# Final phase of the expert value sum: order of the last two V tiles across the four output parts, and the hand-off to the closing adds and stores

A Trainium2 kernel in raw Bass, reviewed for correctness before it was run.

## The reference

~~~python
import math
import jax, jax.numpy as jnp
from jax import lax
import numpy as np
D_MODEL = 1024
BATCH = 1
SEQ = 256
DEPTH = 1
HEAD_DIM = 64
NSA_HEADS = 8
NSA_GROUPS = 2
NSA_HPG = NSA_HEADS // NSA_GROUPS
CMP_LEN = 32
CMP_STRIDE = 16
CMP_HIDDEN = 256
SEL_BLOCK = 64
SEL_TOPN = 16
WINDOW = 512
SB_HEADS = 8
Q_BLOCK = 128
ROPE_THETA = 10000.0
PEER_HEADS = 8
PEER_NKEYS = 128
PEER_N_EXPERTS = PEER_NKEYS * PEER_NKEYS
PEER_QDIM = 256
PEER_TOPK = 16
PEER_CHUNK = 128
EPS = 1e-6
NEG = -1e30
NSA_W = NSA_HEADS * HEAD_DIM
KV_W = NSA_GROUPS * HEAD_DIM
SB_W = SB_HEADS * HEAD_DIM
IN_WIDTH = NSA_W + 6 * KV_W + 3 * NSA_HEADS + 3 * SB_W + 2 * D_MODEL
kernel_name = "hybrid_nsa_stickbreaking_peer_block"
def rms_norm(x, g):
    xf = x.astype(jnp.float32)
    return xf * lax.rsqrt(jnp.mean(xf * xf, axis=-1, keepdims=True) + EPS) * g.astype(jnp.float32)
def rope(x, pos):
    half = HEAD_DIM // 2
    freqs = ROPE_THETA ** (-jnp.arange(half, dtype=jnp.float32) / half)
    ang = pos.astype(jnp.float32)[:, None] * freqs[None, :]
    cos, sin = jnp.cos(ang), jnp.sin(ang)
    x1, x2 = x[..., :half], x[..., half:]
    return jnp.concatenate([x1 * cos - x2 * sin, x2 * cos + x1 * sin], axis=-1)
def compress(tok, pos_emb, w1, w2):
    s = tok.shape[2]
    nc = (s - CMP_LEN) // CMP_STRIDE + 1
    idx = jnp.arange(nc)[:, None] * CMP_STRIDE + jnp.arange(CMP_LEN)[None, :]
    blocks = tok[:, :, idx] + pos_emb.astype(jnp.float32)
    flat = blocks.reshape(blocks.shape[0], blocks.shape[1], nc, CMP_LEN * HEAD_DIM)
    return jax.nn.gelu(flat @ w1) @ w2
def token_mixers(xn, w_in, q_norm_g, k_norm_g, cmp_pos_k, cmp_pos_v, cmp_k_w1, cmp_k_w2,
                 cmp_v_w1, cmp_v_w2, w_branch_nsa, w_branch_sb, w_out):
    b, s, _ = xn.shape
    scale = 1.0 / math.sqrt(HEAD_DIM)
    pos = jnp.arange(s)
    proj = xn @ w_in
    c0 = NSA_W
    c1 = c0 + 6 * KV_W
    c2 = c1 + 3 * NSA_HEADS
    c3 = c2 + 3 * SB_W
    q_n, kv_n, g_n, qkv_sb, br_g = jnp.split(proj, [c0, c1, c2, c3], axis=-1)
    q = q_n.reshape(b, s, NSA_GROUPS, NSA_HPG, HEAD_DIM).transpose(0, 2, 3, 1, 4)
    q = rope(rms_norm(q, q_norm_g), pos)
    kv = kv_n.reshape(b, s, 6, NSA_GROUPS, HEAD_DIM).transpose(2, 0, 3, 1, 4)
    k_c, v_c, k_s, v_s, k_w, v_w = kv[0], kv[1], kv[2], kv[3], kv[4], kv[5]
    nc = (s - CMP_LEN) // CMP_STRIDE + 1
    cmp_end = jnp.arange(nc) * CMP_STRIDE + CMP_LEN - 1
    kc = rope(rms_norm(compress(k_c, cmp_pos_k, cmp_k_w1, cmp_k_w2), k_norm_g[0]), cmp_end)
    vc = compress(v_c, cmp_pos_v, cmp_v_w1, cmp_v_w2)
    k_s = rope(rms_norm(k_s, k_norm_g[1]), pos)
    k_w = rope(rms_norm(k_w, k_norm_g[2]), pos)
    ns = s // SEL_BLOCK
    n_sel = min(SEL_TOPN, ns)
    ks_blocks = k_s.reshape(b, NSA_GROUPS, ns, SEL_BLOCK, HEAD_DIM)
    vs_blocks = v_s.reshape(b, NSA_GROUPS, ns, SEL_BLOCK, HEAD_DIM)
    pad = ((0, 0), (0, 0), (WINDOW, 0), (0, 0))
    kw_pad = jnp.pad(k_w, pad)
    vw_pad = jnp.pad(v_w, pad)
    g_nsa = jax.nn.sigmoid(g_n.reshape(b, s, 3, NSA_GROUPS, NSA_HPG).transpose(2, 0, 3, 4, 1))
    c_start = jnp.arange(nc) * CMP_STRIDE
    j_start = jnp.arange(ns) * SEL_BLOCK
    overlap = jnp.clip(jnp.minimum(c_start[:, None] + CMP_LEN, j_start[None, :] + SEL_BLOCK)
                       - jnp.maximum(c_start[:, None], j_start[None, :]), 0).astype(jnp.float32) / CMP_LEN
    bi = jnp.arange(b)[:, None, None, None]
    gi = jnp.arange(NSA_GROUPS)[None, :, None, None]
    blk = jnp.arange(ns)
    sb = qkv_sb.reshape(b, s, 3, SB_HEADS, HEAD_DIM).transpose(2, 0, 3, 1, 4)
    q_sb, k_sb, v_sb = sb[0], sb[1], sb[2]
    def block_fn(bidx):
        t0 = bidx * Q_BLOCK
        t = t0 + jnp.arange(Q_BLOCK)
        qb = lax.dynamic_slice_in_dim(q, t0, Q_BLOCK, axis=3)
        sc = jnp.einsum('bghtd,bgcd->bghtc', qb, kc) * scale
        cmask = cmp_end[None, :] <= t[:, None]
        has_c = (t >= CMP_LEN - 1).astype(jnp.float32)[:, None]
        pc = jax.nn.softmax(jnp.where(cmask, sc, NEG), axis=-1) * has_c
        o_cmp = jnp.einsum('bghtc,bgcd->bghtd', pc, vc)
        imp = jnp.einsum('bghtc,cj->bgtj', pc, overlap)
        cur = t // SEL_BLOCK
        forced = (blk[None, :] == 0) | (blk[None, :] == cur[:, None]) | (blk[None, :] == cur[:, None] - 1)
        valid = blk[None, :] * SEL_BLOCK <= t[:, None]
        score = jnp.where(forced, 1e4, jnp.where(valid, imp, -1e4))
        _, sel = lax.top_k(score, n_sel)
        ks_g = ks_blocks[bi, gi, sel]
        vs_g = vs_blocks[bi, gi, sel]
        ss = jnp.einsum('bghtd,bgtnld->bghtnl', qb, ks_g) * scale
        spos = sel[..., None] * SEL_BLOCK + jnp.arange(SEL_BLOCK)
        smask = spos <= t[None, None, :, None, None]
        ps = jax.nn.softmax(jnp.where(smask[:, :, None], ss, NEG), axis=(-2, -1))
        o_sel = jnp.einsum('bghtnl,bgtnld->bghtd', ps, vs_g)
        kwb = lax.dynamic_slice_in_dim(kw_pad, t0, WINDOW + Q_BLOCK, axis=2)
        vwb = lax.dynamic_slice_in_dim(vw_pad, t0, WINDOW + Q_BLOCK, axis=2)
        wpos = t0 - WINDOW + jnp.arange(WINDOW + Q_BLOCK)
        wmask = (wpos[None, :] >= 0) & (wpos[None, :] <= t[:, None]) & (wpos[None, :] > t[:, None] - WINDOW)
        sw = jnp.einsum('bghtd,bgkd->bghtk', qb, kwb) * scale
        pw = jax.nn.softmax(jnp.where(wmask, sw, NEG), axis=-1)
        o_win = jnp.einsum('bghtk,bgkd->bghtd', pw, vwb)
        gb = lax.dynamic_slice_in_dim(g_nsa, t0, Q_BLOCK, axis=4)[..., None]
        o_nsa = gb[0] * o_cmp + gb[1] * o_sel + gb[2] * o_win
        qsb = lax.dynamic_slice_in_dim(q_sb, t0, Q_BLOCK, axis=2)
        z = jnp.einsum('bhtd,bhsd->bhts', qsb, k_sb) * scale
        m = pos[None, :] < t[:, None]
        l1m = jnp.where(m, jax.nn.log_sigmoid(-z), 0.0)
        after = lax.cumsum(l1m, axis=3, reverse=True) - l1m
        a_w = jnp.where(m, jnp.exp(jax.nn.log_sigmoid(z) + after), 0.0)
        o_sb = jnp.einsum('bhts,bhsd->bhtd', a_w, v_sb)
        return o_nsa, o_sb
    o_nsa_all, o_sb_all = lax.map(block_fn, jnp.arange(s // Q_BLOCK))
    o_nsa = o_nsa_all.transpose(1, 0, 4, 2, 3, 5).reshape(b, s, NSA_W)
    o_sb = o_sb_all.transpose(1, 0, 3, 2, 4).reshape(b, s, SB_W)
    gate_a, gate_b = jnp.split(jax.nn.sigmoid(br_g), 2, axis=-1)
    merged = gate_a * (o_nsa @ w_branch_nsa) + gate_b * (o_sb @ w_branch_sb)
    return merged @ w_out
def peer(xn, wq, subkeys, u, v):
    d = xn.shape[-1]
    tokens = xn.reshape(-1, PEER_CHUNK, d)
    def chunk_fn(xc):
        q = (xc @ wq).reshape(PEER_CHUNK, PEER_HEADS, 2, PEER_QDIM // 2)
        sc = jnp.einsum('thpd,pkd->thpk', q, subkeys)
        sv, si = lax.top_k(sc, PEER_TOPK)
        cand = sv[:, :, 0, :, None] + sv[:, :, 1, None, :]
        cv, ci = lax.top_k(cand.reshape(PEER_CHUNK, PEER_HEADS, PEER_TOPK * PEER_TOPK), PEER_TOPK)
        i1 = jnp.take_along_axis(si[:, :, 0], ci // PEER_TOPK, axis=-1)
        i2 = jnp.take_along_axis(si[:, :, 1], ci % PEER_TOPK, axis=-1)
        e = i1 * PEER_NKEYS + i2
        g = jax.nn.softmax(cv.astype(jnp.float32), axis=-1)
        act = jax.nn.gelu(jnp.einsum('td,thkd->thk', xc, u[e]))
        return jnp.einsum('thk,thkd->td', g * act, v[e])
    return lax.map(chunk_fn, tokens).reshape(xn.shape)
def setup_inputs(seed: int = 0) -> dict:
    key = jax.random.key(seed)
    ks = jax.random.split(key, 20)
    f = jnp.float32
    nrm = lambda k, shape, sc: jax.random.normal(k, shape, f) * sc
    L = DEPTH
    return {
        "x": nrm(ks[0], (BATCH, SEQ, D_MODEL), 1.0),
        "norm1_g": 1.0 + nrm(ks[1], (L, D_MODEL), 0.02),
        "w_in": nrm(ks[2], (L, D_MODEL, IN_WIDTH), D_MODEL ** -0.5),
        "q_norm_g": 1.0 + nrm(ks[3], (L, HEAD_DIM), 0.02),
        "k_norm_g": 1.0 + nrm(ks[4], (L, 3, HEAD_DIM), 0.02),
        "cmp_pos_k": nrm(ks[5], (L, CMP_LEN, HEAD_DIM), 0.1),
        "cmp_pos_v": nrm(ks[6], (L, CMP_LEN, HEAD_DIM), 0.1),
        "cmp_k_w1": nrm(ks[7], (L, CMP_LEN * HEAD_DIM, CMP_HIDDEN), (CMP_LEN * HEAD_DIM) ** -0.5),
        "cmp_k_w2": nrm(ks[8], (L, CMP_HIDDEN, HEAD_DIM), CMP_HIDDEN ** -0.5),
        "cmp_v_w1": nrm(ks[9], (L, CMP_LEN * HEAD_DIM, CMP_HIDDEN), (CMP_LEN * HEAD_DIM) ** -0.5),
        "cmp_v_w2": nrm(ks[10], (L, CMP_HIDDEN, HEAD_DIM), CMP_HIDDEN ** -0.5),
        "w_branch_nsa": nrm(ks[11], (L, NSA_W, D_MODEL), NSA_W ** -0.5),
        "w_branch_sb": nrm(ks[12], (L, SB_W, D_MODEL), SB_W ** -0.5),
        "w_out": nrm(ks[13], (L, D_MODEL, D_MODEL), D_MODEL ** -0.5),
        "norm2_g": 1.0 + nrm(ks[14], (L, D_MODEL), 0.02),
        "peer_w_query": nrm(ks[15], (L, D_MODEL, PEER_HEADS * PEER_QDIM), D_MODEL ** -0.5),
        "peer_subkeys": nrm(ks[16], (L, 2, PEER_NKEYS, PEER_QDIM // 2), (PEER_QDIM // 2) ** -0.5),
        "peer_u": nrm(ks[17], (L, PEER_N_EXPERTS, D_MODEL), D_MODEL ** -0.5),
        "peer_v": nrm(ks[18], (L, PEER_N_EXPERTS, D_MODEL), 0.5),
    }
def reference(x, norm1_g, w_in, q_norm_g, k_norm_g, cmp_pos_k, cmp_pos_v, cmp_k_w1, cmp_k_w2,
              cmp_v_w1, cmp_v_w2, w_branch_nsa, w_branch_sb, w_out, norm2_g, peer_w_query,
              peer_subkeys, peer_u, peer_v):
    h = x.astype(jnp.float32)
    for l in range(DEPTH):
        xn = rms_norm(h, norm1_g[l])
        h = h + token_mixers(xn, w_in[l], q_norm_g[l], k_norm_g[l], cmp_pos_k[l], cmp_pos_v[l],
                             cmp_k_w1[l], cmp_k_w2[l], cmp_v_w1[l], cmp_v_w2[l],
                             w_branch_nsa[l], w_branch_sb[l], w_out[l])
        hn = rms_norm(h, norm2_g[l])
        h = h + peer(hn, peer_w_query[l], peer_subkeys[l], peer_u[l], peer_v[l])
    return h.astype(x.dtype)
_drawn_inputs = setup_inputs
def setup_inputs(seed=0):
    import zlib
    import numpy as np
    out = dict(_drawn_inputs(seed))
    spreads = {}
    factors = {'q_norm_g': 4.612, 'k_norm_g': 5.526, 'cmp_pos_k': 2.995}
    for name, (base, spread) in spreads.items():
        noise = np.random.default_rng([zlib.crc32(name.encode()), seed]).standard_normal(out[name].shape)
        drawn = base * np.exp(spread * noise) if base else spread * noise
        out[name] = __import__('jax').numpy.asarray(drawn.astype(out[name].dtype))
    for name, factor in factors.items():
        out[name] = (out[name] * factor).astype(out[name].dtype)
    return out
~~~

## The kernel before

This version passed the check below.

Parts that the change does not touch are left out, as marked.

~~~python
from contextlib import ExitStack
import numpy as np
import concourse.bass as bass
from concourse import mybir
F32 = mybir.dt.float32
F32R = mybir.dt.float32r
U32 = mybir.dt.uint32
ALU = mybir.AluOpType
ACT = mybir.ActivationFunctionType
AXX = mybir.AxisListType.X
P = 128
D = 1024
T = 256
TB = T // P
KT = D // P
HD = 64
NH = 8
NG = 2
NC_ = (T - 32) // 16 + 1
CL = 32
CH = 256
TOPK = 16
NK = 128
NBLK = 128
EPS = 1e-6
NEG = -1e30
SCALE = 0.125
T_KC, T_VC = 0, 1
T_KV, T_Q = (2, 3, 5, 7), (10, 12, 14, 16)
T_W1 = (4, 6, 8, 9, 11, 13, 15, 17)
T_QSB, T_KSB = 18, 22
T_VSB = 26
T_GATE = 30
T_BR = 46
T_WQ = 62
N_PRE = 78
N_ALL = N_PRE + 2 * NBLK
RING = 4
SPLIT = 3
UNROLL = 12
WARM = 3
ROUTER = 62
NGRP = T // 4
HALF = NBLK // 2
EARLY = 7
TILES_KEYS, TILES_PAIRS = 14, 25
TILES_NUMBERS = ROUTER - 2 - TILES_KEYS - TILES_PAIRS
PARAMS = dict(g2=8, qg=64, kgc=64, kgs=128, posk=16, posv=16, w2k=128, w2v=128, subk=256, gw=192)
CONSTS = dict(cos=128, sin=128, cosc=64, sinc=64, tri=128, ones=128, mask=384 + 2 * NC_, msb=384, hasc=1, fold=32)
KEPT = dict(ident=128, iota=128, iota16=16, g1=8)
# ... lines 51 to 56 left out
PAR, NPAR = offsets(PARAMS)
CST, NCST = offsets(CONSTS)
KEP, NKEP = offsets(KEPT)
def build(nc, x_d, wpre_d, u_d, v_d, par_d, cst_d, kep_d, out_d):
    with ExitStack() as ctx:
        def sb(name, shape, dt=F32):
            return ctx.enter_context(nc.sbuf_tensor(name, shape, dt))
        def sem(name):
            return ctx.enter_context(nc.semaphore(name))
        bank = [ctx.enter_context(nc.psum_tensor(f"bank{i}", [P, 512], F32)) for i in range(8)]
        u_bank = (bank[4], bank[5], bank[3])
        big = sb("big", [P, NBLK * T])
        raw = sb("raw", [P, RING, 1024])
        hi = sb("hi", [P, SPLIT, 1024], F32R)
        lo = sb("lo", [P, SPLIT, 1024], F32R)
        xhi = sb("xhi", [P, 8, T], F32R)
        xlo = sb("xlo", [P, 8, T], F32R)
        auxh = sb("auxh", [P, SPLIT * T], F32R)
        auxl = sb("auxl", [P, SPLIT * T], F32R)
        kep = sb("kep", [P, NKEP])
        eT = sb("eT", [P, 3, T])
        gw2 = sb("gw2", [P, T, 2], F32R)
        same = sb("same", [P, 2, 4, HALF])
        oneA = sb("oneA", [P, 2, 4, 2, HALF], F32R)
        gsum = sb("gsum", [P, HALF, 4])
        oneB = sb("oneB", [P, 2, 4, P], F32R)
        flatA, flatB = (oneA[:, :, :, :, :].rearrange("p q t r k -> p (q t r k)"),
                        oneB[:, :, :, :].rearrange("p q t k -> p (q t k)"))
        flatG = gw2[:, :, :].rearrange("p t r -> p (t r)")
        ohi = [flat[:, z * T:(z + 1) * T] for flat, n in ((flatB, 4), (auxh, 3), (flatG, 1)) for z in range(n)]
        olo = [flat[:, z * T:(z + 1) * T] for flat, n in ((flatA, 4), (auxl, 3)) for z in range(n)] + [flatG[:, T:2 * T]]
        out_parts = ((0, 4, flatB, flatA), (4, 3, auxh[:, :], auxl[:, :]), (7, 1, flatG[:, 0:T], flatG[:, T:2 * T]))
        mixh, mixl = xhi[:, 0:2, :], xlo[:, 0:2, :]
        pieces = [flat[:, z * T:(z + 1) * T] for flat, n in (
            (flatB, 4), (flatA, 4), (auxh, 3), (auxl, 3), (gw2[:, :, :].rearrange("p t r -> p (t r)"), 2)) for z in range(n)]
        xqh, xql = pieces[:KT], pieces[KT:]
        gwh, gwl = (gw2[:, :, :].rearrange("p t r -> p (t r)")[:, z * 192:(z + 1) * 192] for z in range(2))
        at = [0]
        def carve(n, start=None):
            if start is not None:
                at[0] = start
            a = at[0]
            at[0] += n
            assert at[0] <= NBLK * T
            return big[:, a:a + n]
        h = carve(TB * D).rearrange("p (b d) -> p b d", b=TB)
        par = carve(NPAR)
        cst = carve(NCST)
        def pv(k):
            a, n = PAR[k]
            return par[:, a:a + n]
        def cv_(k):
            a, n = CST[k]
            return cst[:, a:a + n]
        ident = kep[:, KEP["ident"][0]:KEP["ident"][0] + P]
        iota = kep[:, KEP["iota"][0]:KEP["iota"][0] + P]
        iota16 = kep[:, KEP["iota16"][0]:KEP["iota16"][0] + 16]
        g1 = kep[:, KEP["g1"][0]:KEP["g1"][0] + 8]
        xs = carve(TB * D).rearrange("p (b d) -> p b d", b=TB)
        st = carve(64)
        eps = carve(1)
        gcq, gsq = (carve(128).rearrange("p (b d) -> p b d", b=2) for _ in range(2))
        gck, gsk = (carve(256).rearrange("p (b s d) -> p b s d", b=2, s=2) for _ in range(2))
        gcc, gsc = carve(64), carve(64)
        nrm_at = at[0]
        nrm_n, nrm_a, nrm_b, nrm_q, nrm_c = carve(512), carve(512), carve(512), carve(512), carve(128)
        qrot = carve(1024).rearrange("p (b c) -> p b c", b=2)
        krdup = carve(1024).rearrange("p (b s c) -> p b s c", b=2, s=4)
# ... lines 125 to 182 left out
        N = {}
# ... lines 184 to 189 left out
        def splits(n):
            return n - sum(w < n for w in T_W1)
        def slot(n):
            return splits(n) % SPLIT
        def slot_user(n):
            m = n - 1
            while not is_split(m) or splits(m) > splits(n) - SPLIT:
                m -= 1
            return m
# ... lines 199 to 202 left out
        def mix_splits(i):
            first = branch_tile(i) + SPLIT
            return range(first, first + (1 if i == 0 else 3 if i == 7 else 2))
        def each_tile(eng, count, body):
            steps = count // UNROLL
            if steps > 1:
# ... lines 209 to 211 left out
                for j in range(count - steps * UNROLL):
                    body(steps, j)
            else:
                for j in range(count):
                    body(0, j)
        block = ctx.enter_context(nc.Block())
        @block.sync
        def _(sp):
            for b in range(TB):
                sp.dma_start(h[:, b, :], x_d[b * P:(b + 1) * P, :]).then_inc(x_in[b], 16)
            sp.dma_start(kep[:, :], kep_d).then_inc(kep_in, 16)
            def load(slot, src):
                sp.dma_start(raw[:, slot, :], src).then_inc(loaded[slot], 16)
            load(0, wpre_d[0])
            load(1, wpre_d[1])
            sp.dma_start(par, par_d).then_inc(par_in, 16)
            load(2, wpre_d[2])
            sp.dma_start(cst, cst_d).then_inc(cst_in, 16)
            load(3, wpre_d[3])
            w1_between = {5: (0, 1), 7: (2, 3), 10: (4, 5), 12: (6,), 14: (7,)}
            for n in range(RING, T_QSB + RING):
                if is_split(n):
                    sp.wait_ge(lo_done, splits(n) - RING + 1)
                    load(splits(n) % RING, wpre_d[n])
                for z in w1_between.get(n, ()):
                    sp.dma_start(w1[:, z, :], wpre_d[T_W1[z]]).then_inc(w1_in[z], 16)
            def stream(src, first, at_, count):
                def one(i, j):
                    sp.wait_ge(lo_done, i * UNROLL + splits(first + at_ + j - RING + 1))
                    load(splits(first + at_ + j) % RING,
                         src[bass.ds(i * UNROLL + (at_ + j), 1)].rearrange("a p c -> (a p) c"))
                each_tile(sp, count, one)
            begin = T_QSB + RING
            stream(wpre_d, 0, begin, T_WQ + 8 - begin)
            sp.wait_ge(S("h_sum"), 2 * TB)
            for b in range(TB):
                sp.dma_start(out_d[b * P:(b + 1) * P, :], h[:, b, :]).then_inc(S("h_saved"), 16)
            stream(wpre_d, 0, T_WQ + 8, N_PRE - T_WQ - 8)
            stream(u_d, N_PRE, 0, NBLK)
            stream(v_d, N_PRE + NBLK, 0, HALF)
            sp.wait_ge(S("h_saved"), 16 * TB)
            sp.wait_ge(tile_used, N_PRE + NBLK + T // 32)
            for b in range(TB):
                sp.dma_start(h[:, b, :], out_d[b * P:(b + 1) * P, :]).then_inc(S("h_back"), 16)
            stream(v_d, N_PRE + NBLK, HALF, HALF)
            for b in range(TB):
                for f in range(2):
                    c = slice(f * 512, (f + 1) * 512)
                    sp.wait_ge(S("out_ready"), 2 * b + f + 1)
                    sp.dma_start(out_d[b * P:(b + 1) * P, c], h[:, b, c]).then_inc(S("stored"), 16)
            sp.wait_ge(S("stored"), 32 * TB)
        @block.tensor
        def _(pe):
            def need(n):
                pe.wait_ge(hi_done, splits(n + 1))
                pe.wait_ge(lo_done, splits(n + 1))
            def tposed(n, out, x_ready=None):
                need(n)
                s = slot(n)
                for k in range(KT):
                    if x_ready is not None:
                        pe.wait_ge(S("xlo_ready"), x_ready + k + 1)
                    xh, xl = (xhi[:, k, :], xlo[:, k, :]) if n < T_WQ else (xqh[k], xql[k])
                    wh, wl = hi[:, s, k * P:(k + 1) * P], lo[:, s, k * P:(k + 1) * P]
                    pe.matmul(out, wh, xh, start=(k == 0), stop=False)
                    pe.matmul(out, wh, xl, start=False, stop=False)
                    m = pe.matmul(out, wl, xh, start=False, stop=(k == KT - 1))
                m.then_inc(tile_used, 1)
            def tposed_low_last(n, out):
                s = slot(n)
                pe.wait_ge(hi_done, splits(n + 1))
                xx = [(xhi[:, k, :], xlo[:, k, :]) if n < T_WQ else (xqh[k], xql[k]) for k in range(KT)]
                for k, (xh, xl) in enumerate(xx):
                    wh = hi[:, s, k * P:(k + 1) * P]
                    pe.matmul(out, wh, xh, start=(k == 0), stop=False)
                    pe.matmul(out, wh, xl, start=False, stop=False)
                pe.wait_ge(lo_done, splits(n + 1))
                for k, (xh, _) in enumerate(xx):
                    m = pe.matmul(out, lo[:, s, k * P:(k + 1) * P], xh, start=False, stop=(k == KT - 1))
                m.then_inc(tile_used, 1)
            def normal(n, i, outs):
                need(n)
                s = slot(n)
                for b in range(TB):
                    for kk in range(2):
                        k = 2 * i + kk
                        wh, wl = hi[:, s, kk * 512:kk * 512 + 512], lo[:, s, kk * 512:kk * 512 + 512]
                        xh, xl = xhi[:, k, b * P:(b + 1) * P], xlo[:, k, b * P:(b + 1) * P]
                        pe.matmul(outs[b], xh, wh, start=(k == 0), stop=False)
                        pe.matmul(outs[b], xh, wl, start=False, stop=False)
                        m = pe.matmul(outs[b], xl, wh, start=False, stop=(k == KT - 1))
                m.then_inc(tile_used, 1)
            def transpose_x():
                for b in range(TB):
                    pe.wait_ge(S("xs_ready"), b + 1)
                    for k in range(KT):
                        m = pe.matmul(bank[4 + k // 2][:, (k % 2) * T + b * P:(k % 2) * T + (b + 1) * P],
                                      h[:, b, k * P:(k + 1) * P], xs[:, b, 0:P], start=True, stop=True)
                        if b and k % 2:
                            m.then_inc(S("xT_ready"), 1)
            def transpose_h():
# ... lines 313 to 332 left out
            def compress(w, i):
# ... lines 334 to 339 left out
                for jj in range(4):
                    a = w * 480 + (4 * i + jj) * 30
                    m = pe.matmul(bank[1 + w][32 * jj:32 * jj + 32, 0:CH], stok[:, a:a + 32],
                                  w1[:, 4 * w + i, jj * CH:(jj + 1) * CH], start=(i == 0), stop=(i == 3))
                m.then_inc(tile_used, 1)
            def gate_logits():
                pe.wait_ge(S("gw_split"), 1)
# ... lines 347 to 476 left out
            def log_sums(p):
                pe.wait_ge(S("l_masked"), p + 1)
                for i in range(2):
                    L = stick_l[:, i, :]
# ... lines 481 to 532 left out
            def branch(i):
# ... lines 534 to 540 left out
                for br in range(2):
# ... lines 542 to 544 left out
                    for k in range(4):
# ... lines 546 to 549 left out
                        m = pe.matmul(out, wl, ohi[4 * br + k], start=False, stop=(k == 3))
                m.then_inc(tile_used, 1)
            branch(0)
            for i in range(8):
# ... lines 554 to 571 left out
                else:
                    for f in range(2):
                        for b in range(TB):
# ... lines 575 to 577 left out
                            if 2 * f + b < 3:
                                m.then_inc(S("mixed"), 1)
                m.then_inc(tile_used, 1)
            def key_scores(j):
                pe.wait_ge(S("bank45_read"), j + 1)
# ... lines 583 to 592 left out
            for i in range(NH):
# ... lines 594 to 597 left out
                for p_ in range(2):
                    out = bank[4 + i % 2][:, p_ * T:(p_ + 1) * T]
                    if i == 0 and p_ == 1:
                        tposed_low_last(T_WQ + 1, out)
                    else:
                        tposed(T_WQ + 2 * i + p_, out, x_ready=KT if i + p_ == 0 else None)
                if i == 1:
                    rstd_rows()
                if i >= 1:
                    key_scores(i - 1)
            V0 = N_PRE + NBLK
            def loop_need(i, n):
                pe.wait_ge(hi_done, i * UNROLL + splits(n + 1))
                pe.wait_ge(lo_done, i * UNROLL + splits(n + 1))
            def u_tile(i, j, base):
                n, pair = N_PRE + base + j, (base + j) // 2
                if (base + j) % 2 == 0:
                    pe.wait_ge(S("bank45_read"), i * (UNROLL // 2) + (pair + NH - 2))
                loop_need(i, n)
                s = slot(n)
                out = u_bank[pair % 3][:, ((base + j) % 2) * T:((base + j) % 2 + 1) * T]
                for k in range(KT):
                    wh, wl = hi[:, s, k * P:(k + 1) * P], lo[:, s, k * P:(k + 1) * P]
                    pe.matmul(out, wh, xhi[:, k, :], start=(k == 0), stop=False)
                    pe.matmul(out, wh, xlo[:, k, :], start=False, stop=False)
                    m = pe.matmul(out, wl, xhi[:, k, :], start=False, stop=(k == KT - 1))
                m.then_inc(tile_used, 1)
            def g_group(i, j, base):
                g = base + j
                pe.wait_ge(S("oneA_ready"), i * UNROLL + (g + 1))
                pe.wait_ge(S("oneB_ready"), i * UNROLL + (g + 1))
                pe.wait_ge(S("bank67_read"), i * UNROLL + (g + 1))
                for t in range(4):
                    m = pe.matmul(bank[6 + g % 2][:, 2 * t * HALF:2 * (t + 1) * HALF], oneB[:, g % 2, t, :],
                                  oneA[:, g % 2, t, :, :], start=True, stop=True)
                m.then_inc(S("g_ready"), 1)
            pe.wait_ge(S("bank45_read"), NH - 1)
            pe.wait_ge(S("xn_lo"), KT)
            u_tile(0, 0, 0)
            key_scores(NH - 1)
            each_tile(pe, ROUTER - 1, lambda i, j: u_tile(i, j, 1))
            pe.wait_ge(S("key_numbers"), 32)
            for w, src in enumerate((i1f, i2f)):
                for b in range(TB):
                    m = pe.transpose(bank[6][:, w * T + b * P:w * T + (b + 1) * P], src[:, b * P:(b + 1) * P], ident)
            m.then_inc(S("keysT"), 1)
            pe.wait_ge(S("router"), 1)
            for b in range(TB):
                m = pe.transpose(bank[7][:, b * P:(b + 1) * P], gwt[:, b * P:(b + 1) * P], ident)
            m.then_inc(S("routerT"), 1)
            for j in range(ROUTER, HALF):
                u_tile(0, j, 0)
            def g_and_u(i, j):
                g_group(i, j, 0)
                u_tile(i, j, HALF)
            each_tile(pe, NGRP, g_and_u)
            g_group(0, 0, NGRP)
            def v_tile(i, j, base, first=False, last=False, parts=None):
                n = V0 + base + j
                s, z = slot(n), n % SPLIT
                loop_need(i, n)
                if parts is None:
                    pe.wait_ge(S("wlo_done"), i * UNROLL + (base + j + 1))
                for b in range(TB):
                    if parts is not None:
                        pe.wait_ge(S("wlo_done" if b else "wlo_tokens"), base + j + 1 if b else parts)
                    c0 = z * T + b * P
                    wh, wl = auxh[:, c0:c0 + P], auxl[:, c0:c0 + P]
                    three = ((wh, hi), (wh, lo), (wl, hi))
                    if not last:
                        for st_, (a_, w_) in enumerate(three):
                            for f in range(2):
                                m = pe.matmul(bank[2 * b + f][:, :], a_, w_[:, s, f * 512:(f + 1) * 512],
                                              start=(first and st_ == 0), stop=False, skip_group_check=True)
                    else:
                        for f in range(2):
                            for st_, (a_, w_) in enumerate(three):
                                m = pe.matmul(bank[2 * b + f][:, :], a_, w_[:, s, f * 512:(f + 1) * 512],
                                              start=False, stop=(st_ == 2), skip_group_check=True)
                            m.then_inc(S("sum_ready"), 1)
                if not last:
                    m.then_inc(tile_used, 1)
            def g_and_v(i, j):
                g_group(i, j, NGRP + 1)
                v_tile(i, j, 1)
            v_tile(0, 0, 0, first=True, parts=1)
            each_tile(pe, NGRP - 1, g_and_v)
            v_tile(0, 0, HALF, parts=2)
            each_tile(pe, HALF - 2, lambda i, j: v_tile(i, j, HALF + 1))
            v_tile(0, 0, NBLK - 1, last=True)
        @block.scalar
        def _(act):
            own = [0]
            def link(ins):
                own[0] += 1
                ins.then_inc(act_step, 1)
                act.wait_ge(act_step, own[0])
            def split_hi(n):
                act.wait_ge(loaded[splits(n) % RING], 16 * (splits(n) // RING + 1))
                if n >= SPLIT:
                    act.wait_ge(tile_used, slot_user(n) + 1)
                act.activation(hi[:, slot(n), :], raw[:, splits(n) % RING, :], ACT.Copy).then_inc(hi_done, 1)
            def squares(b):
                act.activation(xs[:, b, :], h[:, b, :], ACT.Square, accum_out=st[:, b:b + 1]).then_inc(S("sq"), 1)
            def rstd(u, v):
                act.wait_ge(S("var"), u)
                link(act.activation(v, v, ACT.Ln))
                act.activation(v, v, ACT.Exp, scale=-0.5).then_inc(S("rs"), 1)
            def x_hi(k, which):
                act.wait_ge(S("xT_ready"), (which * KT + k) // 2 + 1)
                act.activation(xhi[:, k, :] if which == 0 else xqh[k], bank[4 + k // 2][:, (k % 2) * T:(k % 2 + 1) * T],
                               ACT.Copy, scale=(g1 if which == 0 else pv("g2"))[:, k:k + 1]).then_inc(S("xhi_ready"), 1)
            def xn_hi(k):
                act.wait_ge(S("xn"), k + 1)
                act.activation(xhi[:, k, :], xn[:, k % 2, :], ACT.Copy).then_inc(S("xn_hi"), 1)
            LN_EXP, GELU = "natural_log_exp_and_others", "gelu_apprx_tanh_and_others"
            act.preload_act_table_set(LN_EXP)
            for b in range(TB):
                act.wait_ge(x_in[b], 16)
                squares(b)
# ... lines 718 to 728 left out
            for n in (2, 3, 5, 7, 10, 12):
                split_hi(n)
            act.wait_ge(tile_used, T_KV[3] + 1)
            for b in range(TB):
                m = act.activation(nrm_a[:, b * T:(b + 1) * T], bank[6 + b][:, 0:T], ACT.Square)
# ... lines 734 to 737 left out
            def hidden_parts(w):
                act.wait_ge(tile_used, T_W1[4 * w + 3] + 1)
                act.activation(hparts[:, w, :], bank[1 + w][:, 0:CH], ACT.Copy).then_inc(S("hid_parts"), 1)
            act.wait_ge(S("gn_ready"), 1)
# ... lines 742 to 747 left out
            split_hi(19)
            act.wait_ge(tile_used, T_Q[3] + 1)
            act.wait_ge(S("krot"), 1)
            for b in range(TB):
# ... lines 752 to 763 left out
            def qksb_out(i):
                act.wait_ge(tile_used, T_QSB + 2 * i + 2)
                dst = (qsbT if i < 2 else ksbT)[:, 2 * (i % 2):2 * (i % 2) + 2, :]
                act.activation(dst, bank[(0, 3)[i % 2]][:, :].rearrange("p (a t) -> p a t", a=2), ACT.Copy,
                               scale=SCALE if i < 2 else 1.0).then_inc(S("qksb_out"), 1)
            split_hi(22)
            qksb_out(0)
# ... lines 771 to 808 left out
            def gate_exp(g):
                act.wait_ge(tile_used, T_GATE + g + 1)
                act.activation(gates[:, g, :], bank[0][:, 0:T], ACT.Exp,
                               scale=-1.0).then_inc(S("gate_exp"), 1)
# ... lines 813 to 865 left out
            for i in range(8):
                act.wait_ge(S("merged"), i + 1)
                if i >= 2:
                    act.wait_ge(tile_used, out_tile(i - 2) + 1)
                act.activation(mixh[:, i % 2, :], mrg[:, i % 2, 512:768],
                               ACT.Copy).then_inc(S("mrg_hi"), 1)
# ... lines 872 to 896 left out
            def loop_hi(i, n):
                act.wait_ge(loaded[splits(n) % RING], i * (16 * (UNROLL // RING)) + 16 * (splits(n) // RING + 1))
                act.wait_ge(tile_used, i * UNROLL + (n - SPLIT + 1))
                act.activation(hi[:, slot(n), :], raw[:, splits(n) % RING, :], ACT.Copy).then_inc(hi_done, 1)
            def gelu_pair(i, j, base):
                if (base + j) % 2:
                    act.wait_ge(tile_used, i * UNROLL + (N_PRE + base + j + 1))
                    act.activation(big[:, bass.ds(i * (UNROLL * T) + (base + j - 1) * T, 2 * T)],
                                   u_bank[(base + j) // 2 % 3][:, :], ACT.Gelu_apprx_tanh).then_inc(S("bank45_read"), 1)
# ... lines 906 to 992 left out
        def _(dve):
# ... lines 994 to 1010 left out
            def norm_block(b):
                ssq, v, y, t = (st[:, c + b:c + b + 1] for c in (0, 2, 8, 4))
                dve.wait_ge(S("sq"), b + 1)
                dve.tensor_scalar(v, ssq, 1.0 / D, EPS, ALU.mult, ALU.add).then_inc(S("var0"), 1)
                dve.wait_ge(S("var0"), b + 1)
                dve.wait_ge(S("rs0"), b + 1)
# ... lines 1017 to 1046 left out
            def windows(w):
                dve.wait_ge(tile_used, w + 1)
                pos = pv("posk" if w == 0 else "posv")
                for g in range(NG):
# ... lines 1051 to 1081 left out
            split_lo(12)
            def rotate(p_, n, a_, b_, src, y, gc, gs, outs, done):
                nh = src.shape[1]
                yb = y.unsqueeze(2).broadcast_to([p_, nh, HD])
# ... lines 1086 to 1099 left out
            def gate_values():
# ... lines 1101 to 1107 left out
                link(m)
                dve.tensor_scalar(ggate[:, :, 4:5], ggate[:, :, 4:5], cv_("hasc"), None, ALU.mult).then_inc(S("gates_n"), 1)
            dve.wait_ge(S("sqk"), 1)
            link(dve.tensor_reduce(st[:, 48:56], heads(nrm_a, 8), AXX, ALU.add))
# ... lines 1112 to 1171 left out
            def mask_scores(p, br):
                q = p % 2
                dve.wait_ge(S("scores"), 2 * p + br + 1 if p else 2 - br)
                if p >= 2 and br == 0:
                    dve.wait_ge(S("cmpT"), 2 * (p - 1))
# ... lines 1177 to 1181 left out
            def maxima(p):
# ... lines 1183 to 1188 left out
                link(dve.tensor_reduce(att[:, q, :, 4:6], sm[q][:, :, 384:414].rearrange("p i (b c) -> p i b c", b=2),
                                       AXX, ALU.max))
                dve.tensor_scalar(att[:, q, :, 6:12], att[:, q, :, 0:6], -SCALE, None, ALU.mult).then_inc(S("negmax"), 1)
            def stick_logs(p):
                dve.wait_ge(S("softplus"), p + 1)
# ... lines 1194 to 1214 left out
            normalise(0, 0)
            dve.wait_ge(tile_used, T_VSB + 4)
            for b in range(TB):
                dve.tensor_copy(vsb[:, b, :], bank[6 + b][:, :]).then_inc(S("vsb_out"), 1)
# ... lines 1219 to 1252 left out
            for i in range(8):
                q = i % 2
                dve.wait_ge(S("gate_sig"), i + 1)
                dve.wait_ge(tile_used, branch_tile(i) + 1)
                if i >= 2:
                    dve.wait_ge(S("mrg_hi"), i - 1)
# ... lines 1259 to 1262 left out
                dve.wait_ge(S("mrg_read"), i + 1)
                dve.tensor_tensor(mrg[:, q, 512:768], mrg[:, q, 0:T], mrg[:, q, T:512], ALU.add).then_inc(S("merged"), 1)
                dve.wait_ge(S("mrg_hi"), i + 1)
                dve.tensor_tensor(mixl[:, q, :], mrg[:, q, 512:768],
# ... lines 1267 to 1269 left out
            for f in range(2):
                for b in range(TB):
                    if 2 * f + b < 3:
                        dve.wait_ge(S("mixed"), 2 * f + b + 1)
                    else:
                        dve.wait_ge(tile_used, T_WQ)
                    c = slice(f * 512, (f + 1) * 512)
                    dve.tensor_tensor(h[:, b, c], h[:, b, c], bank[2 * b + f][:, :], ALU.add).then_inc(S("h_sum"), 1)
            for k in range(KT):
                x_lo(k, 1)
# ... lines 1280 to 1300 left out
            def chains(ops):
                first = own[0]
                for k, op in enumerate(ops):
                    if k >= 2:
                        dve.wait_ge(dve_step, first + k - 1)
                    own[0] += 1
                    op().then_inc(dve_step, 1)
                dve.wait_ge(dve_step, own[0])
            def top16(pair, w_):
                ops = [lambda c=c, s_=s_, v_=v_: dve.max(v_[:, 0:8], s_) for c, (s_, v_) in enumerate(pair)]
                ops += [lambda c=c, s_=s_, v_=v_: dve.max_index(sti[c][:, 0:8], v_[:, 0:8], s_)
# ... lines 1312 to 1339 left out
            for c in range(0, 16, 2):
# ... lines 1341 to 1345 left out
                for x in range(2):
                    dve.tensor_scalar(sta[x], sti[x], 4, None, ALU.logical_shift_right).then_inc(S("pairs_chosen"), 1)
                    m = dve.tensor_scalar(stb[x], sti[x], 15, None, ALU.bitwise_and)
                link(m)
# ... lines 1350 to 1356 left out
            def sum_picked(c):
                dve.wait_ge(S("picked"), 2 * (c + 1))
                for side, dst in enumerate((i1f, i2f)):
                    dve.tensor_reduce(dst[:, c * 16:c * 16 + 16], eq[c % 2][side], AXX, ALU.add).then_inc(S("key_numbers"), 1)
            for c in range(16):
                if c >= 2:
# ... lines 1363 to 1391 left out
            def rows_a(i, j, base):
# ... lines 1393 to 1395 left out
                w_ = gw2[:, bass.ds(i * (4 * UNROLL) + 4 * (g % NGRP), 4), :].bitcast(F32)
                dve.tensor_tensor(oneA[:, g % 2, :, :, :], eq_, w_.unsqueeze(3).broadcast_to([P, 4, 2, HALF]),
                                  ALU.mult).then_inc(S("oneA_ready"), 1)
            def add_parts(i, j, base):
                g = base + j
                dve.wait_ge(S("g_ready"), i * UNROLL + (g + 1))
                dve.wait_ge(S("weighed"), i * UNROLL + (g + 1))
                parts = bank[6 + g % 2][:, :].rearrange("p (t r e) -> p e t r", t=4, r=2)
                dve.tensor_reduce(gsum[:, :, :], parts, AXX, ALU.add).then_inc(S("bank67_read"), 1)
            def weigh(i, j, base):
                g = base + j
                e0 = 0 if g < NGRP else HALF
                dve.wait_ge(S("bank67_read"), i * UNROLL + (g + 3))
                w4 = by_block[:, e0:e0 + HALF, bass.ds(i * (4 * UNROLL) + 4 * (g % NGRP), 4)]
# ... lines 1410 to 1425 left out
            dve.tensor_copy(gsum[:, 0, 0:1], eT[:, 2, 0:1]).then_inc(S("weighed"), 1)
            def group_step(i, j, base, keys=True, rows=True):
                add_parts(i, j, base)
                if keys:
                    keys_equal(i, j, base + 3)
                weigh(i, j, base)
                if rows:
                    rows_a(i, j, base + 2)
            def u_step_g(i, j):
                group_step(i, j, 0)
                loop_lo(i, N_PRE + HALF + j + SPLIT)
            each_tile(dve, NGRP - 4, u_step_g)
            for j in range(NGRP - 4, NGRP - 1):
                u_step_g(0, j)
            group_step(0, NGRP - 1, 0)
            V0 = N_PRE + NBLK
            add_parts(0, 0, NGRP)
            keys_equal(0, 0, NGRP + 3)
            dve.wait_ge(S("bank45_read"), NH + NBLK // 2)
            weigh(0, 0, NGRP)
            rows_a(0, 0, NGRP + 2)
            loop_lo(0, N_PRE + NBLK - 1 + SPLIT)
            def v_step_g(i, j):
                group_step(i, j, NGRP + 1)
                loop_lo(i, V0 + j + SPLIT)
            each_tile(dve, NGRP - 4, v_step_g)
            for j in range(NGRP - 4, NGRP - 1):
                group_step(0, j, NGRP + 1, keys=False, rows=j == NGRP - 4)
                loop_lo(0, V0 + j + SPLIT)
            loop_lo(0, V0 + NGRP - 1 + SPLIT)
            each_tile(dve, HALF - SPLIT, lambda i, j: loop_lo(i, V0 + HALF + j + SPLIT))
            dve.wait_ge(S("h_back"), 16 * TB)
            for b in range(TB):
                for f in range(2):
                    dve.wait_ge(S("sum_ready"), 2 * b + f + 1)
                    c = slice(f * 512, (f + 1) * 512)
                    dve.tensor_tensor(h[:, b, c], h[:, b, c], bank[2 * b + f][:, :], ALU.add).then_inc(S("out_ready"), 1)
        @block.gpsimd
        def _(pool):
            msb = cv_("msb").unsqueeze(1).broadcast_to([P, 2, 384])
            for p in range(4):
                pool.wait_ge(S("z_read"), p + 1)
                if p == 0:
                    pool.wait_ge(S("probs"), 2)
                if p:
                    pool.wait_ge(S("after"), p)
                pool.tensor_tensor(stick_l, stick_x, msb, ALU.mult).then_inc(S("l_masked"), 1)
                pool.wait_ge(S("x_exp"), p + 1)
                if p:
                    pool.wait_ge(S("osb"), p)
                pool.tensor_tensor(stick_a, stick_x, msb, ALU.mult).then_inc(S("a_ready"), 1)
            def xn_lo(k):
                pool.wait_ge(S("xn_hi"), k + 1)
                pool.tensor_tensor(xlo[:, k, :], xn[:, k % 2, :], xhi[:, k, :].bitcast(F32),
                                   ALU.subtract).then_inc(S("xn_lo"), 1)
            pool.wait_ge(S("rB"), 1)
            for k in range(KT):
                if k >= 2:
                    pool.wait_ge(S("xn_lo"), k - 1)
                pool.tensor_tensor(xn[:, k % 2, :], xqh[k].bitcast(F32), xql[k].bitcast(F32), ALU.add).then_inc(S("xn_sum"), 1)
                if k:
                    xn_lo(k - 1)
                pool.wait_ge(S("xn_sum"), k + 1)
                pool.tensor_tensor(xn[:, k % 2, :], xn[:, k % 2, :], rB, ALU.mult).then_inc(S("xn"), 1)
            xn_lo(KT - 1)
            pool.wait_ge(S("keys_chosen"), 1)
            for c in range(16):
# ... lines 1493 to 1496 left out
                pool.tensor_tensor(stg[c % 4].rearrange("p (a b) -> p a b", a=16), s1, s2,
                                   ALU.add).then_inc(S("pair_sums"), 1)
            for c in range(16):
                for side in range(2):
# ... lines 1501 to 1514 left out
            distances(0, 1, 0)
            each_tile(pool, NGRP - 2, lambda i, j: distances(i, j, 2))
            V0 = N_PRE + NBLK
            def w_lo(i, b):
                s = (V0 + b) % SPLIT
                pool.wait_ge(S("whi_done"), i * UNROLL + (b + 1))
                pool.tensor_tensor(auxl[:, s * T:(s + 1) * T], big[:, bass.ds(i * (UNROLL * T) + b * T, T)],
                                   auxh[:, s * T:(s + 1) * T].bitcast(F32), ALU.subtract).then_inc(S("wlo_done"), 1)
            def w_lo_tokens(b, tb, ready, count, done):
                pool.wait_ge(S(ready), count)
                c0 = (V0 + b) % SPLIT * T + tb * P
                pool.tensor_tensor(auxl[:, c0:c0 + P], big[:, b * T + tb * P:b * T + (tb + 1) * P],
                                   auxh[:, c0:c0 + P].bitcast(F32), ALU.subtract).then_inc(S(done), 1)
            def w_lo_behind_rows(i, j):
                pool.wait_ge(S("oneA_ready"), i * UNROLL + (NGRP + SPLIT + j + 1))
# ... lines 1530 to 1620 left out
def kernel(**inputs):
# ... lines 1622 to 1629 left out
    args = [nc.dram_tensor(k, x.shape, mybir.dt.from_np(x.dtype), kind="ExternalInput").ap() for k, x in arrays.items()]
    args.append(nc.dram_tensor("out_d", (T, D), F32, kind="ExternalOutput").ap())
# ... lines 1632 to 1635 left out
~~~

## The change

The last two V tiles are taken together and worked output part by output part, so that the first quarter of the result is complete earlier. Each part receives the matmuls of tiles 126 and 127 back to back and then raises `sum_ready`. The vector engine can therefore add the residual, and the sync engine store that part, while the tensor engine is still working on the remaining parts. A table `out_parts_v` gives block, first column and width of each part, and all three engines loop over it.

~~~diff
--- before.py
+++ after.py
@@ -90,8 +90,9 @@
         pieces = [flat[:, z * T:(z + 1) * T] for flat, n in (
             (flatB, 4), (flatA, 4), (auxh, 3), (auxl, 3), (gw2[:, :, :].rearrange("p t r -> p (t r)"), 2)) for z in range(n)]
         xqh, xql = pieces[:KT], pieces[KT:]
         gwh, gwl = (gw2[:, :, :].rearrange("p t r -> p (t r)")[:, z * 192:(z + 1) * 192] for z in range(2))
+        out_parts_v = ((0, 0, 512), (0, 512, 512), (1, 0, 512), (1, 512, 512))
         at = [0]
         def carve(n, start=None):
             if start is not None:
                 at[0] = start
@@ -253,14 +254,12 @@
             sp.wait_ge(tile_used, N_PRE + NBLK + T // 32)
             for b in range(TB):
                 sp.dma_start(h[:, b, :], out_d[b * P:(b + 1) * P, :]).then_inc(S("h_back"), 16)
             stream(v_d, N_PRE + NBLK, HALF, HALF)
-            for b in range(TB):
-                for f in range(2):
-                    c = slice(f * 512, (f + 1) * 512)
-                    sp.wait_ge(S("out_ready"), 2 * b + f + 1)
-                    sp.dma_start(out_d[b * P:(b + 1) * P, c], h[:, b, c]).then_inc(S("stored"), 16)
-            sp.wait_ge(S("stored"), 32 * TB)
+            for z, (b, c, w) in enumerate(out_parts_v):
+                sp.wait_ge(S("out_ready"), z + 1)
+                sp.dma_start(out_d[b * P:(b + 1) * P, c:c + w], h[:, b, c:c + w]).then_inc(S("stored"), 16)
+            sp.wait_ge(S("stored"), 16 * len(out_parts_v))
         @block.tensor
         def _(pe):
             def need(n):
                 pe.wait_ge(hi_done, splits(n + 1))
@@ -651,9 +650,9 @@
                 g_group(i, j, 0)
                 u_tile(i, j, HALF)
             each_tile(pe, NGRP, g_and_u)
             g_group(0, 0, NGRP)
-            def v_tile(i, j, base, first=False, last=False, parts=None):
+            def v_tile(i, j, base, first=False, parts=None):
                 n = V0 + base + j
                 s, z = slot(n), n % SPLIT
                 loop_need(i, n)
                 if parts is None:
@@ -663,29 +662,35 @@
                         pe.wait_ge(S("wlo_done" if b else "wlo_tokens"), base + j + 1 if b else parts)
                     c0 = z * T + b * P
                     wh, wl = auxh[:, c0:c0 + P], auxl[:, c0:c0 + P]
                     three = ((wh, hi), (wh, lo), (wl, hi))
-                    if not last:
-                        for st_, (a_, w_) in enumerate(three):
-                            for f in range(2):
-                                m = pe.matmul(bank[2 * b + f][:, :], a_, w_[:, s, f * 512:(f + 1) * 512],
-                                              start=(first and st_ == 0), stop=False, skip_group_check=True)
-                    else:
+                    for st_, (a_, w_) in enumerate(three):
                         for f in range(2):
-                            for st_, (a_, w_) in enumerate(three):
-                                m = pe.matmul(bank[2 * b + f][:, :], a_, w_[:, s, f * 512:(f + 1) * 512],
-                                              start=False, stop=(st_ == 2), skip_group_check=True)
-                            m.then_inc(S("sum_ready"), 1)
-                if not last:
-                    m.then_inc(tile_used, 1)
+                            m = pe.matmul(bank[2 * b + f][:, :], a_, w_[:, s, f * 512:(f + 1) * 512],
+                                          start=(first and st_ == 0), stop=False, skip_group_check=True)
+                m.then_inc(tile_used, 1)
+            def last_two():
+                for b, c, w in out_parts_v:
+                    for j in (NBLK - 2, NBLK - 1):
+                        n = V0 + j
+                        s, z = slot(n), n % SPLIT
+                        if (b, c) == (0, 0):
+                            loop_need(0, n)
+                            pe.wait_ge(S("wlo_done"), j + 1)
+                        c0 = z * T + b * P
+                        wh, wl = auxh[:, c0:c0 + P], auxl[:, c0:c0 + P]
+                        for st_, (a_, w_) in enumerate(((wh, hi), (wh, lo), (wl, hi))):
+                            m = pe.matmul(bank[2 * b + c // 512][:, c % 512:c % 512 + w], a_, w_[:, s, c:c + w],
+                                          start=False, stop=(j == NBLK - 1 and st_ == 2), skip_group_check=True)
+                    m.then_inc(S("sum_ready"), 1)
             def g_and_v(i, j):
                 g_group(i, j, NGRP + 1)
                 v_tile(i, j, 1)
             v_tile(0, 0, 0, first=True, parts=1)
             each_tile(pe, NGRP - 1, g_and_v)
             v_tile(0, 0, HALF, parts=2)
-            each_tile(pe, HALF - 2, lambda i, j: v_tile(i, j, HALF + 1))
-            v_tile(0, 0, NBLK - 1, last=True)
+            each_tile(pe, HALF - 3, lambda i, j: v_tile(i, j, HALF + 1))
+            last_two()
         @block.scalar
         def _(act):
             own = [0]
             def link(ins):
@@ -1454,13 +1459,12 @@
                 loop_lo(0, V0 + j + SPLIT)
             loop_lo(0, V0 + NGRP - 1 + SPLIT)
             each_tile(dve, HALF - SPLIT, lambda i, j: loop_lo(i, V0 + HALF + j + SPLIT))
             dve.wait_ge(S("h_back"), 16 * TB)
-            for b in range(TB):
-                for f in range(2):
-                    dve.wait_ge(S("sum_ready"), 2 * b + f + 1)
-                    c = slice(f * 512, (f + 1) * 512)
-                    dve.tensor_tensor(h[:, b, c], h[:, b, c], bank[2 * b + f][:, :], ALU.add).then_inc(S("out_ready"), 1)
+            for z, (b, c, w) in enumerate(out_parts_v):
+                dve.wait_ge(S("sum_ready"), z + 1)
+                dve.tensor_tensor(h[:, b, c:c + w], h[:, b, c:c + w], bank[2 * b + c // 512][:, c % 512:c % 512 + w],
+                                  ALU.add).then_inc(S("out_ready"), 1)
         @block.gpsimd
         def _(pool):
             msb = cv_("msb").unsqueeze(1).broadcast_to([P, 2, 384])
             for p in range(4):
~~~

## The check

The check is the build for the chip, then a run in the instruction-level simulator with its race detector on. The run must end, and the outputs must be finite and agree with the reference within bounds. The ways it can end:

A. it passes
B. a data race: two accesses to the same memory (SBUF, PSUM or DRAM) that nothing orders, a PSUM bank conflict among them
C. a semaphore race: a wait that different increments can meet, or an increment or clear that is not ordered with a wait and can change what the wait sees
D. deadlock or hang: instructions wait on each other for ever, whether the build finds the cycle, the simulator stops, or the run times out
E. NaN or inf turns up in an output or on the way
F. wrong values: finite, but they differ from the reference by more than the check allows
G. a read of memory that was never written or still holds another tile's data, or an access out of bounds
H. the build refuses the kernel: no space, an operand or instruction that the hardware rules do not allow, or a check of the builder such as low-precision accumulation
I. the chip stops the program with an error

## The review, before the run

**Tile coverage.** Tile 0 is `v_tile(0, 0, 0, ...)`. The `g_and_v` loop covers 1..63 and the call with `parts=2` covers 64. `each_tile(pe, HALF - 3, ...)` with base 65 runs 61 bodies, tiles 65..125: five steps of 12, then `body(5, 0)`, which gives 60 + 65 = 125. `last_two` takes 126 and 127. No tile is lost or repeated. `UNROLL` is 12, a multiple of both `SPLIT` and `RING`, so the slots computed from `n` stay right.

**`tile_used`: the place of least trust.** Tile 126 used to increment it and no longer does, so its final value is V0 + 126 instead of V0 + 127. A consumer needing more would hang.
- `loop_hi` waits for `n - SPLIT + 1`, which for n = V0 + 127 is V0 + 125. That is met once tile 124 is done, inside the loop.
- `loop_lo` ends at the same n, V0 + HALF + 60 + 3 = V0 + 127. It reuses the same three slots, so it needs no more.
- The producer of `auxh` is not shown. It reuses a slot of three, so block 127 needs tile 124. Waiting one tile too far would still be met by tile 125.
- `w_lo` waits only on `whi_done`.
- The SP wait is `N_PRE + NBLK + T // 32`, V0 + 8, long past. SP's `stream` waits on `lo_done`.

No visible wait needs the lost increment.

**Slots in flight.** Tiles 126 and 127 occupy two different slots out of three in `hi`, `lo`, `auxh` and `auxl`. No tile 128 exists to overwrite either while the later parts read them again. Tile 127 replaces tile 124, whose `tile_used` increment comes before `last_two`.

**Waits in `last_two`.** `loop_need(0, n)` and `wlo_done >= j + 1` (127, then 128) are issued only for part (0, 0). PE issues in order, so the other three parts follow those waits. For both tiles the wait comes before the first read. `wlo_done` counts whole blocks here, as the old code assumed with `base + j + 1`. The low half is computed from `auxh`, so it covers the high half too.

**PSUM.** `bank[2 * b + c // 512]` maps the parts to banks 0, 1, 2 and 3, with columns 0..511. All these matmuls have `start=False`, so nothing clears the sums. `stop` is set once per bank, on the third product of tile 127. `m.then_inc(S("sum_ready"), 1)` stands outside the `j` loop, so it rides on the last matmul of that part. PE never writes the bank afterwards. DVE reads bank z after `sum_ready >= z + 1` while PE writes a later bank, so there is no bank conflict.

**Closing chain.** There are four `sum_ready` and four `out_ready` increments, in the same order as before. `stored` reaches 64, and `16 * len(out_parts_v)` is 64, the old `32 * TB`. `h_back` is still awaited at 32 before `h` is updated, so the reads of `out_d` precede its overwriting.

**Numerics.** Within each bank the products still arrive as tile 126 (wh·hi, wh·lo, wl·hi), then tile 127 in that order. The old code had the same order per bank, so the sums should be unchanged.

**Shapes and names.** `w_[:, s, c:c + w]` is at most 512 wide within 1024 columns. The moving and stationary operands keep their dtypes. The loop names `z`, `b`, `c`, `w` become locals of the engine functions. The helpers shown take `w` as a parameter or do not use it, and `last_two` has its own scope.

**Deadlock.** Tile 127's operands depend on tile 124 at most, which PE has finished. The final adds depend on `h_back`, whose DMAs SP issues before it streams the second half of V.

Chances: A 95, B 1, C 0.5, D 1.5, E 0.3, F 0.7, G 0.5, H 0.4, I 0.1.

Forecast: A

## The result

The version passed the check. It also gave the right result on a Trainium2 chip.

## An earlier try

An earlier version of this change failed with a data race:

~~~text
PsumBankConflict: PSUM bank conflict (core 0): DVE READ(bank3) and the earlier PE WRITE(bank3) both use PSUM bank 3, partitions 0-31, and nothing orders them: the earlier instruction is PE instruction #6939 and engine DVE is only synchronized with PE instructions through #6933. Two engines may not access one 2048-byte PSUM bank within the same 32-partition quadrant at the same time, reads included and whether or not their bytes overlap (here partitions 0-127 on PE and 0-127 on DVE): the bank is one single-ported RAM per partition and the hardware does not arbitrate. On trn2 the NEFF runs to completion and NRT reports TRAINIUM_NC_ERROR_TYPE_PSUM_COLLISION (NRT_EXEC_COMPLETED_WITH_ERR, code 1004), a colliding read can return corrupted data and a colliding Activation or DVE write is mostly dropped; measured for every pairing of a PE write, an Activation read or write and a DVE read or write in one block, clean across quadrants and across banks. Order the two with a semaphore wait, or put them on different banks. (neuron-cc's scheduler fences such pairs, in a pass concourse does not run; Tile serializes the accesses to each PSUM bank.)
[cut]
~~~

From that version to this one:

~~~diff
--- before.py
+++ after.py
@@ -85,19 +85,19 @@
         flatG = gw2[:, :, :].rearrange("p t r -> p (t r)")
         ohi = [flat[:, z * T:(z + 1) * T] for flat, n in ((flatB, 4), (auxh, 3), (flatG, 1)) for z in range(n)]
         olo = [flat[:, z * T:(z + 1) * T] for flat, n in ((flatA, 4), (auxl, 3)) for z in range(n)] + [flatG[:, T:2 * T]]
         out_parts = ((0, 4, flatB, flatA), (4, 3, auxh[:, :], auxl[:, :]), (7, 1, flatG[:, 0:T], flatG[:, T:2 * T]))
         mixh, mixl = xhi[:, 0:2, :], xlo[:, 0:2, :]
         pieces = [flat[:, z * T:(z + 1) * T] for flat, n in (
             (flatB, 4), (flatA, 4), (auxh, 3), (auxl, 3), (gw2[:, :, :].rearrange("p t r -> p (t r)"), 2)) for z in range(n)]
         xqh, xql = pieces[:KT], pieces[KT:]
         gwh, gwl = (gw2[:, :, :].rearrange("p t r -> p (t r)")[:, z * 192:(z + 1) * 192] for z in range(2))
-        out_parts_v = ((0, 0, 512), (0, 512, 512), (1, 0, 512), (1, 512, 256), (1, 768, 256))
+        out_parts_v = ((0, 0, 512), (0, 512, 512), (1, 0, 512), (1, 512, 512))
         at = [0]
         def carve(n, start=None):
             if start is not None:
                 at[0] = start
             a = at[0]
             at[0] += n
             assert at[0] <= NBLK * T
             return big[:, a:a + n]
         h = carve(TB * D).rearrange("p (b d) -> p b d", b=TB)
~~~

## Which parts matter

Each of these was run through the same check:

- the change without its part at lines 257 to 262 (from `for b in range(TB):`) of the kernel before: passed the check
- the change without its part at lines 1458 to 1462 (from `for b in range(TB):`) of the kernel before: passed the check

## Why

**Bank hand-off.** This is the place that broke in the earlier try. The table's four entries map through `bank[2 * b + c // 512]` to banks 0, 1, 2 and 3, one whole bank each. `m.then_inc(S("sum_ready"), 1)` sits outside the `j` loop, so it rides on the last matmul of the part. After that matmul the tensor engine writes only later banks. The vector engine reads a bank after `dve.wait_ge(S("sum_ready"), z + 1)`, when no write to that bank remains.

The earlier try had `(1, 512, 256), (1, 768, 256)` as its last two entries. Both give `2 * b + c // 512` = 3. The fourth `sum_ready` released the read of bank 3 while the fifth part still had to write columns 256 to 511 of it. The tool reported "DVE READ(bank3) and the earlier PE WRITE(bank3)".

The numbers fit. A part is two tiles times three products, six matmuls, and parts after (0, 0) issue no waits. If each `pe.matmul` is one instruction, #6933 closes the fourth part and #6939 is the last matmul of the fifth. The tool says the conflict holds "whether or not their bytes overlap", and the Trainium skill's "PSUM — Partial Sum Buffer" page says the same of disjoint columns in one bank. Merging the two entries was the whole repair.

**Closing loops.** With four parts, the new loops on the sync and vector engines do what the old ones did. `2 * b + f + 1` and `z + 1` both run 1 to 4, the columns are the same, and `32 * TB` equals `16 * len(out_parts_v)`, which is 64. Both runs with one of these parts left out passed. The new behaviour is therefore in the tensor engine's part. With five entries the old vector loop would have read all of bank 3 after the fourth increment (not run).

**Tile coverage.** The 61 trips of `each_tile(pe, HALF - 3, ...)` with base 65 cover tiles 65 to 125, and `last_two` covers 126 and 127. Leaving `HALF - 2` would have added tile 126 twice and given wrong sums (not run).

**The lost increment.** Tile 126 no longer raises `tile_used`. The visible `loop_hi` wait for the last tile needs `n - SPLIT + 1`, V0 + 125, which tile 124 supplies. The run ended, so no wait elsewhere needed more.

**Operands in flight.** All four parts read the slots of tiles 126 and 127 again. These are two of three slots and no tile 128 follows to refill them. The waits `loop_need(0, n)` and `wlo_done >= j + 1` stand in part (0, 0) only. Issue in order on the tensor engine covers the other parts.

**Sums.** Every matmul in `last_two` has `start=False`, so none clears `has_written`. Each bank receives tile 126's three products and then tile 127's, the order of the old code. A `start=True` there would have dropped the earlier tiles' sum (not run).

**Not settled.** No timing is shown, so whether the earlier `sum_ready` saves time is open. The code that fills `auxh` is among the lines left out. Its safety rests on the passing run with the race detector on. No run leaves out the tensor engine's part alone.

## On a chip

The race detector's message judges by what orders the two accesses. That order matters on a chip, since the PSUM page says the hardware neither arbitrates nor stalls a bank collision. Here `sum_ready` is attached to the last matmul itself, as that page's rule asks, and the version gave the right result on a Trainium2 chip. One good run on the chip says nothing of speed, and no measurement is shown.

## The review in hindsight

The forecast was right. The deciding step was "PE never writes the bank afterwards", joined to the mapping of the four parts to banks 0 to 3 and the position of `then_inc` outside the `j` loop. The earlier try failed on exactly that property, when two table entries fell in bank 3.

The review named `tile_used` as the place of least trust. The arithmetic there was sound, but the runs show the bank hand-off to be the more fragile spot. The review closed that spot correctly. It did not say that safety hangs on each table entry owning a whole bank, which is what a finer split of the parts would break.

One line is firmer than its ground: "Tile 127's operands depend on tile 124 at most" covers `auxh` as well, whose producer the review itself called not shown. The result agrees with it.

## What to carry to other kernels

When an output is cut into smaller parts so that a reader can start sooner, map every part to its PSUM bank. Where two parts share a bank and a 32-partition quadrant, check that the reader's wait comes after the last write of both, or that the later write waits for the read, because disjoint columns still collide when one engine reads while the tensor engine writes. When a reordering drops an increment, recount the final value and compare it with the largest wait on that semaphore. When tiles are read again across parts, check that nothing refills their slots before the last part.
